# A change to a kernel

A Trainium2 kernel in Tile. Each change is traced through the code before it is run; then its result is given, and at the end why.

## The inputs

From the reference program:

~~~python
D_MODEL = 2048
BATCH = 1
SEQ = 256
DEPTH = 1
D_MIX = D_MODEL
D_RWKV = D_MIX // 2
RWKV_HEAD = 64
RWKV_HEADS = D_RWKV // RWKV_HEAD
D_POOL = D_MIX - D_RWKV
POOL_WINDOWS = (2, 4, 8, 16)
N_POOL_GROUPS = len(POOL_WINDOWS)
POOL_GROUP = D_POOL // N_POOL_GROUPS
DECAY_LORA = max(32, int(round(1.8 * D_RWKV ** 0.5 / 32)) * 32)
AAA_LORA = max(32, int(round(1.8 * D_RWKV ** 0.5 / 32)) * 32)
GATE_LORA = max(32, int(round(0.6 * D_RWKV ** 0.8 / 32)) * 32)
RWKV_SPLITS = (D_RWKV, 2 * D_RWKV, 3 * D_RWKV, 3 * D_RWKV + DECAY_LORA, 3 * D_RWKV + DECAY_LORA + AAA_LORA)
N_RWKV_COLS = 3 * D_RWKV + DECAY_LORA + AAA_LORA + GATE_LORA
D_IN = N_RWKV_COLS + D_POOL
D_FF = ((8 * D_MODEL // 3 + 255) // 256) * 256
CONV_WIDTH = 3
N_MOD = 6
RMS_EPS = 1e-6
GN_EPS = 64e-5
L2_EPS = 1e-12
ROPE_THETA = 500000.0
NORM_EPS = 1e-6
BLOCK = 128
MAX_POS_OFFSET = 1024
MLA_HEADS = D_MODEL // 128
MLA_NOPE = 128
MLA_ROPE = 64
MLA_V = 128
MLA_QK = MLA_NOPE + MLA_ROPE
def setup_inputs(seed=0):
    out = dict(first_inputs(seed))
    for name, value in second_inputs(seed + 1).items():
        if name != "x":
            out[name + "_2"] = value
    return out
def setup_inputs(seed=0):
    import zlib
    import numpy as np
    out = dict(_drawn_inputs(seed))
    spreads = {}
    factors = {'b_ada': 3.097,
     'w2': 2.704,
     'a0': 4.572,
     'ln_x_w': 4.393,
     'ln_x_b': 8.0,
     'pool_b': 8.0,
     'conv_b': 8.0,
     'g_pre_2': 4.044,
     'g_post_2': 5.399,
     'g_kv_2': 8.0}
    for name, (base, spread) in spreads.items():
        noise = np.random.default_rng([zlib.crc32(name.encode()), seed]).standard_normal(out[name].shape)
        drawn = base * np.exp(spread * noise) if base else spread * noise
        out[name] = jnp.asarray(drawn.astype(out[name].dtype))
    for name, factor in factors.items():
        out[name] = (out[name] * factor).astype(out[name].dtype)
    return out
~~~

## The kernel

This version passes the check below. Parts that the changes do not touch are left out, as marked.

~~~python
import math
from contextlib import ExitStack
import numpy as np
import concourse.bass as bass
import concourse.tile as tile
from concourse import mybir
from concourse._compat import with_exitstack
F32 = mybir.dt.float32
F32R = mybir.dt.float32r
I32 = mybir.dt.int32
AF = mybir.ActivationFunctionType
ALU = mybir.AluOpType
AX = mybir.AxisListType
PSUM = bass.MemoryType.PSUM
P = 128
T = 256
D = 2048
DR = 1024
DFF = 5632
NFF = DFF // P
EPS = 1e-6
GN_EPS = 64e-5
NEG = -1.0e30
TWO_PI = 2.0 * math.pi
WINDOWS = (2, 4, 8, 16)
ROPE_PERM = np.concatenate([np.arange(0, 16), np.arange(32, 48), np.arange(16, 32), np.arange(48, 64)])
_VEC = [
# ... lines 28 to 31 left out
VOFF = {}
# ... lines 33 to 36 left out
NV = _o
_CON = [("ident", 128), ("bones", 128), ("ones", 128), ("fm", 1), ("sm", 1), ("fd", 1), ("sd", 1), ("e16", 16), ("inv", 64), ("sel", 2)]
COFF = {}
# ... lines 40 to 43 left out
NC_ = _o
def _constants():
# ... lines 46 to 51 left out
    con[:, COFF["fm"]] = np.tile(np.concatenate([fq, fq])[ROPE_PERM], 2)
    con[:, COFF["sm"]] = np.tile(np.concatenate([-np.ones(32), np.ones(32)])[ROPE_PERM], 2)
    fq = 1.0 / (np.float32(500000.0) ** (np.arange(0, 32, 2, dtype=np.float32) / np.float32(32)))
    con[:, COFF["fd"]] = np.tile(np.concatenate([fq, fq]), 4)
    con[:, COFF["sd"]] = np.tile(np.concatenate([-np.ones(16), np.ones(16)]), 4)
# ... lines 57 to 84 left out
def _form_b(w, kt=8):
    k, n = w.shape
    w = w.reshape(k // (kt * P), kt, P, n // P, P).transpose(3, 0, 2, 1, 4)
    return np.ascontiguousarray(w).reshape(-1, P, kt * P)
def _form_a(w):
    k, n = w.shape
    w = w.reshape(k // 256, 2, P, n // 512, 512).transpose(3, 0, 2, 1, 4)
    return np.ascontiguousarray(w).reshape(-1, P, 1024)
def _in_pairs():
    r, k, v, lo, xg, po = 0, 1024, 2048, 3072, 3200, 3360
    out = [("l", 0, lo)]
    for g in range(2):
        out += [("k", j, k + P * j) for j in range(4 * g, 4 * g + 4)]
        out += [("r", j, r + P * j) for j in range(4 * g, 4 * g + 4)]
        if g == 0:
            out += [("x", 0, xg)]
        out += [("v", j, v + P * j) for j in range(4 * g, 4 * g + 4)]
    out += [("p", j, po + P * j) for j in range(8)]
    return [out[i:i + 2] for i in range(0, EARLY, 2)], [("y", 0, xg + P)] + out[EARLY:]
EARLY = 16
IN_PAIRS, IN_LATE = _in_pairs()
RESIDENT = 5
GROW_AT, ADA_BY = 4, 4
KEEP = 2200.0
FIRST = 6
# ... lines 110 to 124 left out
def _layout(i):
    i = {k: np.asarray(v) for k, v in i.items()}
    def col(v):
        return np.asarray(v).reshape(-1, P).T
    vec = np.zeros((P, NV), np.float32)
    def put(name, v, at=0):
        c = col(v)
        vec[:, VOFF[name] + at:VOFF[name] + at + c.shape[1]] = c
    put("c", i["c"])
    put("c2", i["c_2"])
# ... lines 135 to 147 left out
    w_in = i["w_in"][0]
    pairs = np.stack([np.concatenate([w_in[:, c:c + P] for _, _, c in p], 1) for p in IN_PAIRS])
    pairs = pairs.reshape(-1, 4, 4, P, 2, P).transpose(1, 0, 3, 4, 2, 5)
    two = i["w_in_2"][0]
# ... lines 152 to 186 left out
class Clock:
    LATENCY = 130.0
    TICK, BUSY = 10240 / 3, 3060
    def __init__(self):
        self.at = dict.fromkeys(("PE", "DVE", "ACT", "POOL", "SP"), 0.0)
        self.done, self.read = {}, {}
        self.columns = {}
        self.on = True
    @staticmethod
    def cells(ap):
        tag = ap.tensor.name.split("_")[0]
        row, n = ap.ap[0]
        p, c = divmod(ap.offset, row)
        e = c + sum((k - 1) * st for st, k in ap.ap[1:] if st > 0)
        for h in range(p // 64, (p + n - 1) // 64 + 1):
            for i in range(c // 64, e // 64 + 1):
                yield tag, h, i
    def when(self, *aps):
        return max(self.done.get(c, 0.0) for ap in aps for c in self.cells(ap))
    def cost(self, engine, op, out, ins):
        n = math.prod(out.shape[1:])
        if engine == "PE":
            if op == "transpose":
                return n * 2 / 2.4
            l = ins[0]
            if l.dtype == F32R:
                return n / 2.4 * (1 if n >= 256 else 4)
            if l.shape[0] <= 64 and l.shape[-1] <= 64:
                return 35 + 0.67 * n
            return max(n * 4 / 2.4, 200) / (4 if l.shape[-1] <= 32 else 1)
        if op == "tensor_reduce":
            n = math.prod(ins[0].shape[1:])
        if engine == "DVE":
            return 60 + n * (6.3 if op == "reciprocal" else 1.05)
        if engine == "ACT":
            return 80 + n * 0.83
        return 60 + n * 2.4
    def note(self, engine, op, a, k):
        ins = [x for x in list(a) + list(k.values()) if hasattr(x, "tensor")]
        out = k.get("out", a[0] if a else None)
        ins = [x for x in ins if x is not out]
        if "dma" in op:
            engine = "SP" if engine == "SP" else "DMA"
            start = self.at.get(engine, 0.0)
            if engine == "SP":
                cost, late = math.prod(out.shape) * 4 / 359.0, 2000.0
            else:
                start, cost, late = max(self.at.values()), 0.0, 3000.0
            ins = []
        else:
            start, cost, late = self.at[engine], None, self.LATENCY
        if "DRam" in type(out.tensor).__name__:
            return
        for x in ins:
            for c in self.cells(x):
                start = max(start, self.done.get(c, 0.0))
        oc = list(self.cells(out))
        for c in oc:
            start = max(start, self.read.get(c, 0.0), self.done.get(c, 0.0) if engine != "PE" else 0.0)
        if cost is None:
            cost = self.cost(engine, op, out, ins)
            if engine == "PE":
                i = int(start // self.TICK)
                if self.columns.get(i - 1, 0) < self.BUSY:
# ... lines 251 to 253 left out
        end = start + cost
        if engine in self.at:
            self.at[engine] = end
        for x in ins:
            for c in self.cells(x):
# ... lines 259 to 262 left out
class Engine:
    def __init__(self, clock, name, engine):
        self.clock, self.name, self.engine = clock, name, engine
    def __getattr__(self, op):
        f = getattr(self.engine, op)
        if not self.clock.on:
            return f
        def call(*a, **k):
            r = f(*a, **k)
            if self.clock.on:
                self.clock.note(self.name, op, a, k)
            return r
        return call
class Engines:
    def __init__(self, clock, nc):
        for n, e in (("vector", "DVE"), ("scalar", "ACT"), ("gpsimd", "POOL"), ("tensor", "PE"), ("sync", "SP")):
            setattr(self, n, Engine(clock, e, getattr(nc, n)))
class Kern:
    RAW, HI, LO = 5, 4, 4
    LEAD, AHEAD = 3, 4
    NSLOT = 37
    def __init__(self, ctx, tc, a, out):
        self.clock = Clock()
        self.nc, self.a, self.out = Engines(self.clock, tc.nc), a, out
        self.timed = []
        self.steps = None
        self.order = (0, 1)
        p = self.const = ctx.enter_context(tc.tile_pool(name="const", bufs=1))
        self.vec = p.tile([P, NV], F32, name="vec")
        self.con = p.tile([P, NC_], F32, name="con")
        self.cs = p.tile([P, 32], F32, name="cs")
        self.mcol = p.tile([P, 6, 16], F32, name="mcol")
        self.scb = p.tile([P, 2, 16], F32, name="scb")
        self.mu1 = p.tile([P, 27], F32, name="mu1")
        self.ka1 = p.tile([P, 8], F32, name="ka1")
        self.st = p.tile([P, 16], F32, name="st")
        self.ssq = p.tile([P, 2, 2, 4], F32, name="ssq")
        self.epsr = p.tile([P, 2], F32, name="epsr")
        self.slots = ctx.enter_context(tc.tile_pool(name="slots", bufs=1))
        self.free_list = list(range(self.NSLOT))
        self.stream = list(range(self.NSLOT, self.NSLOT + self.RAW + self.HI + self.LO))
        self.used = []
        self.held = {}
        self.who, self.own, self.mixers = None, {}, []
        self.ps = ctx.enter_context(tc.tile_pool(name="ps", bufs=1, space=PSUM))
        self.ring_m, self.ring_g = [0, 1, 2], [3, 4, 5, 6]
        self.dram = ctx.enter_context(tc.tile_pool(name="dram", bufs=1, space=bass.MemoryType.DRAM))
        self.gens = []
        self.late = []
        self.flags = set()
    def take(self, dt=F32, stream=False):
        pool = self.stream if stream else self.free_list
        i = pool.pop(0)
        who = "stream" if stream else self.who
        t = self.slots.tile([P, 1024], dt, tag=f"s{i}", bufs=1, name=f"s{i}")
        self.held[id(t)] = (t, i, who)
        self.own[who] = self.own.get(who, 0) + 1
        return t
    def give(self, *ts):
        for t in ts:
            _, i, who = self.held.pop(id(t))
            self.own[who] -= 1
            (self.stream if who == "stream" else self.free_list).append(i)
    def lend(self, n):
        a, b = (self.stream, self.free_list) if n > 0 else (self.free_list, self.stream)
        for _ in range(abs(n)):
            b.append(a.pop(0))
    def room(self):
        return len(self.free_list) - self.extra - sum(self.peak[g] - self.own.get(g, 0) for g in self.mixers if g != self.who)
    def v(self, name, j=0, n=1):
        o = VOFF[name] + j
        return self.vec[:, o:o + n]
    def c(self, name):
        o = COFF[name]
        return self.con[:, o:o + dict(_CON)[name]]
    def bank(self, i):
        return self.ps.tile([P, 512], F32, tag=f"b{i}", name=f"b{i}")
    def pm(self):
        self.ring_m.append(self.ring_m.pop(0))
        return self.bank(self.ring_m[-1])
    def pg(self):
        self.ring_g.append(self.ring_g.pop(0))
        return self.bank(self.ring_g[-1])
    def act(self, out, in_, func=AF.Copy, **k):
        return self.nc.scalar.activation(out=out, in_=in_, func=func, **k)
    def tt(self, out, a, b, op=ALU.mult, eng=None):
        return (eng or self.nc.vector).tensor_tensor(out=out, in0=a, in1=b, op=op)
    def ts(self, out, a, s1, s2=None, op0=ALU.mult, op1=None, eng=None):
        k = {} if op1 is None else {"op1": op1}
        return (eng or self.nc.vector).tensor_scalar(out=out, in0=a, scalar1=s1, scalar2=s2, op0=op0, **k)
    def stt(self, out, a, s, b, op0=ALU.mult, op1=ALU.mult):
        return self.nc.vector.scalar_tensor_tensor(out=out, in0=a, scalar=s, in1=b, op0=op0, op1=op1)
    def mm(self, out, lhsT, rhs, start=True, stop=True):
        return self.nc.tensor.matmul(out, lhsT, rhs, start=start, stop=stop, skip_group_check=True)
    def tr(self, out, in_):
        return self.nc.tensor.transpose(out, in_, self.c("ident"))
    def hl(self, hi, lo, src):
        self.act(hi, src)
        self.tt(lo, src, hi.bitcast(F32), ALU.subtract)
    def hl2(self, t, src):
        v = t.rearrange("p (k x t) -> p k x t", k=2, x=2)
        self.hl(v[:, :, 0], v[:, :, 1], src.rearrange("p (k t) -> p k t", k=2))
    def join(self, out, o):
        self.act(out, o[:, T:])
        self.tt(out, o[:, :T], out, ALU.add)
    def bg(self):
        for x in list(self.late):
            x[0] -= 1
            if x[0] <= 0:
                self.late.remove(x)
                x[1]()
        n = 0
        for g in list(self.gens):
            try:
                n += next(g) != "wait"
            except StopIteration:
                self.gens.remove(g)
                n += 1
            self.who = None
            if n == 2:
                return
    def drain(self, g):
        while g in self.gens:
            self.gens.remove(g)
            for _ in g:
                pass
    def drain_late(self):
        for x in list(self.late):
            x[1]()
        self.late = []
    def need(self, *names):
        return all(n in self.flags for n in names)
    def make_plan(self):
        a = self.a
        plan = []
        def ada(m, kind="ada"):
            src = a["w_ada"] if m < 6 else a["w_ada2"]
            mm = m if m < 6 else m - 6
            out = []
            for h in range(2):
                for k in range(16):
                    c0 = mm * D + h * 1024
                    out.append((kind, (m, h, k), src[k * P:(k + 1) * P, c0:c0 + 1024]))
            return out
        def mix(ws, extra, u=1):
            out, e = [], 0
            for i, w in enumerate(ws):
                out.append(w)
                while e < len(extra) and (i + 1) * len(extra) >= (e + u) * len(ws):
                    out += extra[e:e + u]
                    e += u
            return out + extra[e:]
        def ws(name, n, lo=0):
            return [("w", name, a[name][i]) for i in range(lo, lo + n)]
        def first2(p):
            return [p[0], p[2], p[1], p[3]] + p[4:]
        npair = len(IN_PAIRS)
        for n in range(4):
            e = [("ada0", (n, k), a["w_ada"][k * P:(k + 1) * P, 0:2 * D].rearrange(
# ... lines 422 to 426 left out
        plan += ws("wina", npair, 3 * npair)
        late = ws("winy", 2) + ws("win", 2 * (len(IN_LATE) - 1))
        e = ada(4, "adap") + ada(3, "adap") + ada(2, "adap")
        m = mix(late + ws("wout", 16), e, 2)
        self.hold = len(plan) + [x[1] for x in m].index("wout")
        plan += m + ws("wout", 16, 16)
        plan += mix(first2(ws("wup", 176)) + ws("wdn", 64), ada(5) + ada(7) + ada(6)) + ws("wdn", 24, 64)
        b = 0
        def w2(n):
            nonlocal b
            r = ws("win2", 2 * n, 2 * b)
            b += n
            return r
# ... lines 440 to 456 left out
    def _dma_to(self, n):
        while self.i_dma < min(n, len(self.plan)):
            kind, key, src = self.plan[self.i_dma]
            w = src.shape[-1]
            t = self.take(stream=kind != "ada0")
            dst = t[:, :w]
            if kind == "ada0":
                dst = t.rearrange("p (m c) -> p m c", m=2)
            self.nc.sync.dma_start(out=dst, in_=src)
            self.raws[self.i_dma] = t
            self.i_dma += 1
    def _prep_one(self):
        j = self.i_prep
        self._dma_to(j + 1)
        kind, key, src = self.plan[j]
        t = self.raws.pop(j)
        if kind == "ada":
            self._ada(key, t)
        elif kind == "adap":
            self._adap(key, t)
        elif kind == "ada0":
            self._ada0(key, t)
        else:
            w = src.shape[-1]
            h = self.take(F32R, True)
            l = self.take(F32R, True)
            self.act(h[:, :w], t[:, :w])
            self.tt(l[:, :w], t[:, :w], h[:, :w].bitcast(F32), ALU.subtract)
            self.ready.append((key, h, l))
            self.give(t)
        self.i_prep += 1
        n = j + 1
        w = m = 0
        while n < len(self.plan):
            if self.plan[n][0] == "ada0":
                m += 1
            else:
                w += 1
            if w > self.lim or m > 8:
                break
            n += 1
        self._dma_to(n)
    def prefetch(self, n):
        while len(self.ready) < n and self.i_prep < len(self.plan):
            if self.i_prep >= self.hold and self.plan[self.i_prep][0] == "adap":
                break
            self._prep_one()
    def ada_step(self):
        for _ in range(2):
            if self.plan[self.i_prep][0] == "adap":
                self._prep_one()
    def next(self, name, lead=None, keep=False):
        if not keep:
            self.give(*self.used)
            self.used = []
        self.prefetch((self.lead if lead is None else lead) + 1)
        key, h, l = self.ready.pop(0)
        assert key == name, (key, name)
        self.used += [h, l]
        return h, l
    def _ada(self, key, t):
        m, h, k = key
        c = self.cs[:, (0 if m < 6 else 16) + k:(0 if m < 6 else 16) + k + 1]
        if k == 0:
            self.acc = self.take()
            self.ts(self.acc, t, c)
        else:
            self.stt(self.acc, t, c, self.acc, ALU.mult, ALU.add)
        self.give(t)
        if k == 15:
            acc = self.acc
            if m in (2, 5, 8):
                r = self.row[m, h] = self.take()
                src = self.a["brow"][m // 3:m // 3 + 1, h * 1024:(h + 1) * 1024]
                self.nc.scalar.dma_start(out=r, in_=src.to_broadcast([P, 1024]))
                self.late.append([3, lambda: self._ada_row(m, h, acc)])
            else:
                self.late.append([3, lambda: self._ada_col(m, h, acc)])
    def row_sums(self, pieces, first, last):
        if first:
            self.asum = self.bank(7)
        for i, (w, t) in enumerate(pieces):
            for q in range(2):
                g = 32 * (2 * i + q)
                self.mm(self.asum[g:g + 32], w, t[:, q * 512:(q + 1) * 512], first, last)
    def row_done(self):
        self.fin()
        r = self.ar[:, 512:]
        self.act(r, self.asum)
        return r
    def fin(self):
        f, self.pending = self.pending, None
        if f:
            f()
    def _adap(self, key, t):
        m, h, k = key
        if k % 2 == 0:
            self.even = t
            return
        if k == 1:
            self.acc, self.begun = None, False
        at = self.clock.at
        if at["DVE"] < at["PE"]:
            for i, p in ((k - 1, self.even), (k, t)):
                c = self.cs[:, i:i + 1]
                if self.acc is None:
                    self.acc = self.take()
                    self.ts(self.acc, p, c)
                else:
                    self.stt(self.acc, p, c, self.acc, ALU.mult, ALU.add)
        else:
            w = lambda k: self.ar[:, 32 * k:32 * k + 32]
            self.row_sums([(w(k - 1), self.even), (w(k), t)], not self.begun, k == 15 and self.acc is None)
            self.begun = True
        self.give(self.even, t)
        if k < 15:
            return
        if self.acc is not None:
            self.row_sums([(self.c("ones")[:, :32], self.acc)], not self.begun, True)
            self.give(self.acc)
        s = self.row_done()
        if m == 2:
            r = self.row[m, h] = self.take()
            src = self.a["brow"][0:1, h * 1024:(h + 1) * 1024]
            self.nc.scalar.dma_start(out=r, in_=src.to_broadcast([P, 1024]))
            def fin():
                for n in range(2):
                    o = self.pg()
                    self.mm(o, self.cA[:, 640 + n * P:640 + (n + 1) * P], s)
                    sl = slice(n * 512, (n + 1) * 512)
                    self.tt(r[:, sl], o, r[:, sl], ALU.add)
        else:
            def fin():
                o = self.pg()
                for j in range(4):
                    self.mm(o[:, 2 * j:2 * j + 2], s[:, j * P:(j + 1) * P], self.c("sel"))
                i = m - 1
                v = lambda x: x.rearrange("p (q j) -> p j q", q=2)
                self.tt(v(self.mcol[:, i, 8 * h:8 * h + 8]), o[:, 0:8].rearrange("p (j q) -> p j q", q=2),
                        v(self.v("bm", 16 * i + 8 * h, 8)), ALU.add)
        self.pending = fin
        self.timed.append((self.clock.when(s), lambda: self.pending is fin and self.fin()))
    def _ada0(self, key, t):
        n, k = key
        c = self.cs[:, k:k + 1]
        if k == 1:
            self.acc = t
            self.ts(t, t, c)
        elif k in (4, 7, 10, 12, 14):
            self.stt(self.acc, t, c, self.acc, ALU.mult, ALU.add)
            self.give(t)
        else:
            self.pair.append((self.ar[:, 32 * k:32 * k + 32], t))
            if len(self.pair) == 2:
                self.row_sums(self.pair, k == 2, k == 15)
                self.give(*[t for _, t in self.pair])
# ... lines 613 to 615 left out
    def grow(self, n):
        self.row_sums([(self.c("ones")[:, :32], self.acc)], False, True)
        self.give(self.acc)
        r = self.row_done()
        o = self.bank(7)
        for j in range(4):
            self.mm(o[:, 2 * j:2 * j + 2], r[:, j * P:(j + 1) * P], self.c("sel"))
# ... lines 623 to 636 left out
        return h, l
    def _ada_col(self, m, h, acc):
        o = self.pg()
        for j in range(8):
            self.mm(o[:, j:j + 1], acc[:, j * P:(j + 1) * P], self.c("ones")[:, 0:1])
        i = {0: 0, 1: 1, 3: 2, 4: 3, 6: 4, 7: 5}[m]
        self.tt(self.mcol[:, i, 8 * h:8 * h + 8], o[:, 0:8], self.v("bm", 16 * i + 8 * h, 8), ALU.add)
        self.give(acc)
    def _ada_row(self, m, h, acc):
        r = self.row[m, h]
        for n in range(2):
            o = self.pg()
            self.mm(o, self.c("ones"), acc[:, n * 512:(n + 1) * 512])
            sl = slice(n * 512, (n + 1) * 512)
            self.tt(r[:, sl], o, r[:, sl], ALU.add)
        self.give(acc)
    def form_b(self, name, nk, x):
        o = self.pm()
# ... lines 655 to 665 left out
    def prods_b(self, o, wh, wl, x, ks, nk, order=(0, 1)):
        for i, h in enumerate(order):
            for n, (kk, k) in enumerate(ks):
                s = slice(kk * P, (kk + 1) * P)
                f = k == 0 and i == 0
                e = k == nk - 1 and i == len(order) - 1
                if h == 0:
                    self.mm(o, wh[:, s], x(k), f, e)
                else:
                    self.mm(o[:, T:], wl[:, s], x(k)[:, :T], f, e)
    def prods_b2(self, o, wh, wl, x, ks, nk, h):
        for kk, k in ks:
            s = slice(kk * P, (kk + 1) * P)
            if h == 0:
                self.mm(o, wh[:, s], x(k), k == 0, False)
            else:
                self.mm(o[:, T:], wl[:, s], x(k)[:, :T], False, k == nk - 1)
    def form_b2(self, name):
# ... lines 684 to 711 left out
        for k2 in range(8):
            make(k2)
            if k2 > 1 and k2 < 6:
                w[k2 // 2 - 1, k2 % 2] = self.next(name, 0, k2 > 2)
        self.give(rt)
# ... lines 717 to 729 left out
    def piece_a(self, o, wh, wl, xh, xl, k0, nk, part=(0, 1), halves=(0, 1)):
        for kk in part:
            k = k0 + kk
            s = slice(kk * 512, (kk + 1) * 512)
            f, e = k == 0, k == nk - 1
            for t in halves:
                ts_ = slice(t * P, (t + 1) * P)
                self.mm(o[t], xh(k)[:, ts_], wh[:, s], f, False)
                self.mm(o[t], xl(k)[:, ts_], wh[:, s], False, False)
                self.mm(o[t], xh(k)[:, ts_], wl[:, s], False, e)
    def finish_a(self, name, o, xh, xl, nk, gate, stats, turn=None):
# ... lines 741 to 747 left out
        for i in range(4):
# ... lines 749 to 751 left out
            if i == 1:
                self.drain_late()
            if i == 3 and turn:
                turn(0)
        gate(1)
# ... lines 757 to 759 left out
    def form_a(self, name, nk, xh, xl):
        o = [self.pm(), self.pm()]
        for q in range(nk // 2):
            wh, wl = self.next(name)
            self.piece_a(o, wh, wl, xh, xl, 2 * q, nk)
            if q < nk // 2 - 1:
                self.bg()
        return o
    @staticmethod
    def by4(ts):
        return lambda k: ts[k // 4][:, (k % 4) * T:(k % 4 + 1) * T]
    @staticmethod
    def by2(ts):
        return lambda k: ts[k // 2][:, (k % 2) * 512:(k % 2 + 1) * 512]
    @staticmethod
    def halves(x):
        return (lambda k: x(k)[:, :T]), (lambda k: x(k)[:, T:])
    @staticmethod
    def at4(ts):
        return lambda k: ts[k // 4][:, (k % 4) * T:(k % 4 + 1) * T]
    def rstd(self, dst, ss, n, eps_col=0):
        self.ts(dst, ss, 1.0 / n, EPS, ALU.mult, ALU.add)
        self.act(dst, dst, AF.Sqrt)
        self.nc.vector.reciprocal(dst, dst)
# ... lines 784 to 799 left out
    def diag(self, rs, tt):
        if tt == 0:
            self.dia = self.take()
        self.ts(self.dia[:, tt * P:(tt + 1) * P], self.c("ident"), rs[:, tt:tt + 1])
    def spread(self):
        o = self.pg()
        for tt in range(2):
            sl = slice(tt * P, (tt + 1) * P)
            self.mm(o[:, sl], self.c("ones"), self.dia[:, sl])
        self.give(self.dia)
        return o[:, :T]
    def run(self):
        nc, a = self.nc, self.a
        self.row = {}
        self.make_plan()
        x = [[self.take() for _ in range(2)] for _ in range(2)]
        nc.sync.dma_start(out=self.vec, in_=a["vec"])
        for tt in range(2):
            for h in range(2):
                nc.sync.dma_start(out=x[tt][h], in_=a["x"][tt, :, h * 1024:(h + 1) * 1024])
        nc.sync.dma_start(out=self.con, in_=a["con"])
        self._dma_to(8)
        self.act(self.cs, self.v("c", 0, 32), AF.Silu)
        mu = self.v("mu", 0, 27)
        self.ts(self.mu1, mu, -1.0, 1.0, ALU.mult, ALU.add)
        self.ts(self.ka1, self.v("ka", 0, 8), -1.0, 1.0, ALU.mult, ALU.add)
        nc.gpsimd.memset(self.epsr[:, 0:1], GN_EPS)
        nc.gpsimd.memset(self.epsr[:, 1:2], 0.0)
        self.grown = set()
        self.pair = []
        self.ar = self.take()
        self.act(self.ar[:, :512].rearrange("p (k r) -> p k r", k=16), self.cs[:, 0:16].unsqueeze(2).to_broadcast([P, 16, 32]))
        for _ in range(4):
            self._prep_one()
        rs = self.st[:, 8:10]
        junk = self.take()
        for tt in range(2):
            for h in range(2):
                self.act(junk, x[tt][h], AF.Square, accum_out=self.st[:, 2 * tt + h:2 * tt + h + 1])
        self.give(junk)
        self.tt(rs, self.st[:, 0:4:2], self.st[:, 1:4:2], ALU.add)
        self.rstd(rs, rs, D)
        for tt in range(2):
            for h in range(2):
                if h:
                    self.act(x[tt][h], x[tt][h], AF.Copy, scale=rs[:, tt:tt + 1])
                else:
                    self.ts(x[tt][h], x[tt][h], rs[:, tt:tt + 1])
        self.xT = [self.take() for _ in range(4)]
        for n in range(4):
            for i in range(2):
                o = self.pg()
                for kk in range(2):
                    for tt in range(2):
                        c = (n % 2) * 512 + (2 * i + kk) * P
                        self.tr(o[:, kk * T + tt * P:kk * T + (tt + 1) * P], x[tt][n // 2][:, c:c + P])
                self.act(self.xT[n][:, i * 512:(i + 1) * 512], o)
        self.give(*x[0], *x[1])
        acc = [self.bank(i) for i in range(RESIDENT)]
        spill = {}
        hh, hl = [], []
        while 0 not in self.grown:
            self._prep_one()
        nxt = self.grow(0)
        for n in range(4):
            (h, l), nxt = nxt, None
            if n == 3:
                self.mix_start()
            for i, pair in enumerate(IN_PAIRS):
                wh, wl = self.next("wina", min(self.lead, 2))
                res = i < RESIDENT
                o = acc[i] if res else self.pm() if n == 3 else self.bank(5 + i % 2)
                for t in range(len(pair)):
                    for j in range(4):
                        s = slice((4 * t + j) * P, (4 * t + j + 1) * P)
                        x = slice(j * T, (j + 1) * T)
                        oo = o[:, t * T:(t + 1) * T]
                        self.mm(oo, wh[:, s], h[:, x], (n == 0 or not res) and j == 0 and t == 0, False)
                        self.mm(oo, wh[:, s], l[:, x], False, False)
                        self.mm(oo, wl[:, s], h[:, x], False, (n == 3 or not res) and j == 3)
                if not res:
                    k = i - RESIDENT
                    if n == 0 and k % 2 == 0:
                        spill[k // 2] = self.take()
                    sp = spill[k // 2][:, k % 2 * 512:k % 2 * 512 + 512]
                    if n == 0:
                        self.act(sp, o)
                    else:
                        self.tt(sp, sp, o, ALU.add)
                    o = sp
                if n == 3:
                    if i < len(IN_PAIRS) - 1:
                        self.prefetch(3)
                    for t, (c, j, _) in enumerate(pair):
                        self.mix_in(c, j, o[:, t * T:(t + 1) * T])
                    if not res:
                        if k % 2 or i == len(IN_PAIRS) - 1:
                            self.give(spill.pop(k // 2))
                        for g in list(self.gens):
                            if g[0] <= self.clock.at["PE"]:
                                self.step(g)
                if i == GROW_AT and n < 3:
                    while n + 1 not in self.grown:
                        self._prep_one()
                    nxt = self.grow(n + 1)
            hh.append(h)
            hl.append(l)
        self.run_mix(hh, hl)
        self.block_ffn()
        self.block_two()
    def mod_affine(self, g, sc, sh):
        self.stt(self.scb[:, 0], self.mcol[:, sc], 1.0, self.v(g, 0, 16), ALU.add, ALU.mult)
        return self.scb[:, 0], self.mcol[:, sh]
    def rope_tables(self):
        nc = self.nc
        pt = self.take(I32)
        posi = pt[:, :T]
        self.rope = {}
        nc.gpsimd.dma_start(out=posi, in_=self.a["pos"].to_broadcast([P, T]))
        ws = self.take()
        pos, ang, k = (ws[:, i * T:(i + 1) * T] for i in range(3))
        nc.vector.tensor_copy(pos, posi)
        self.give(pt)
        yield
        tabs = self.take()
        c1 = 6.28125
        c2 = float(np.float32(np.round((TWO_PI - c1) * 2 ** 21) / 2 ** 21))
        c3 = float(np.float32(TWO_PI - c1 - c2))
        t = [tabs[:, i * T:(i + 1) * T] for i in range(4)]
        self.rope = {"m": t[0:2], "d": t[2:4]}
        for n, f in (("m", "fm"), ("d", "fd")):
            r = self.rope[n][1]
            self.ts(ang, pos, self.c(f))
            self.ts(k, ang, 1.0 / TWO_PI, 12582912.0, ALU.mult, ALU.add)
            yield
            self.ts(k, k, -12582912.0, None, ALU.add)
            self.stt(r, k, -c1, ang, ALU.mult, ALU.add)
            yield
            self.stt(r, k, -c2, r, ALU.mult, ALU.add)
            self.stt(r, k, -c3, r, ALU.mult, ALU.add)
            yield
            self.ts(r, r, -3.1415925, 3.1415925, ALU.max, ALU.min)
            yield
        self.give(ws)
        for co, si in self.rope.values():
            self.act(co, si, AF.Sin, scale=0.5)
# ... lines 946 to 952 left out
    def shifted(self, dst, o, m, n=P):
        self.act(dst, o[:n, :T], AF.Copy, scale=self.mu1[:n, m:m + 1])
        self.stt(dst[:, 1:T], o[:n, 0:T - 1], self.v("mu", m)[:n], dst[:, 1:T], ALU.mult, ALU.add)
    def mix_start(self):
# ... lines 957 to 967 left out
        self.extra = 9
        self.gens += [[0.0, self.rwkv(g), g] for g in range(2)]
    def mix_in(self, n, j, o):
        if n == "l":
            self.shifted(self.xa, o, 24)
            self.act(self.thx[:64], self.xa[:64], AF.Tanh)
            self.flags.add("lora")
        elif n == "x":
            self.shifted(self.sg0, o, 25)
            self.act(self.sg0, self.sg0, AF.Sigmoid)
        elif n == "y":
            self.shifted(self.sg1, o, 26, 32)
            self.act(self.sg1, self.sg1, AF.Sigmoid)
            self.flags.add("g")
        elif n == "p":
            if j == 0:
                self.pw = self.take()
                self.extra -= 1
            if j % 4 == 0:
                self.mix[2 + j // 4] = self.take()
                self.extra -= 1
            g = j // 2
            z = self.mix[2 + j // 4][:, (j % 4) * T:(j % 4 + 1) * T]
            if j % 2 == 0:
                while self.pooled < g:
                    x = next(x for x in self.timed if x[1] is self.mixing)
                    self.timed.remove(x)
                    x[1]()
                self.nc.gpsimd.dma_start(
                    out=self.pw[:, 512:].rearrange("p (c d) -> p c d", c=2),
                    in_=self.a["pw"][g].rearrange("(c p) d -> p c d", p=P))
            self.pool_sums(z, self.pw, j % 2, o, g)
            if j % 2:
                self.mixing = lambda: self.pool_mix(g)
                self.timed.append((self.clock.when(z), self.mixing))
        else:
            if j % 4 == 0:
                self.rkv[n, j // 4] = self.take()
                self.extra -= 1
            dst = self.rkv[n, j // 4][:, (j % 4) * T:(j % 4 + 1) * T]
            self.shifted(dst, o, {"r": 0, "k": 8, "v": 16}[n] + j)
            self.flags.add((n, j))
# ... lines 1010 to 1033 left out
    def schedule(self, fill, done=False):
        while self.gens or done and fill:
            now = self.clock.at["PE"]
            x = next((x for x in self.timed if x[0] <= now), None)
            if x:
                self.timed.remove(x)
                x[1]()
                continue
            keep = fill and now - self.filled > KEEP
            if not keep and any(self.step(g) for g in sorted(self.gens, key=lambda g: g[0]) if g[0] <= now):
                continue
            if fill:
                r = next(fill, "end")
                self.filled = self.clock.at["PE"]
                if r == "end":
                    fill = None
                if r != "wait":
                    continue
            for x in sorted(self.gens + self.timed, key=lambda x: x[0]):
                if x in self.timed:
                    self.timed.remove(x)
                    x[1]()
                    break
                if self.step(x):
                    break
            else:
                raise RuntimeError("nothing can go on")
        return fill
    def step(self, g):
        c = self.clock
        self.who = g[2]
        c.last = 0.0
        r = next(g[1], "end")
        self.who = None
        if r == "end":
            self.gens.remove(g)
            self.mixers.remove(g[2])
        elif r == "wait":
            return False
        elif r != "go":
            g[0] = r or c.last
        return True
    def run_mix(self, hh, hl):
# ... lines 1077 to 1086 left out
        self.timed = []
        self.clock.on = False
        self.hold = len(self.plan)
        self.lend(-3)
        self.lim, self.lead = self.RAW, self.LEAD
# ... lines 1092 to 1095 left out
        self.mixers_out(h, l)
        self.give(self.row.pop((2, 0)), self.row.pop((2, 1)))
    def split_mix(self, half):
        h, l = ([self.take(F32R), self.take(F32R)] for _ in range(2))
        for i in range(2):
            m = self.mix[2 * half + i]
            self.hl(h[i], l[i], m)
            self.give(m)
        return h, l
    def pools_out(self):
        while self.pooled < 4 or self.room() < 3:
            yield "wait"
        h, l = self.split_mix(1)
        xh, xl = self.by4(h), self.by4(l)
        self.part = []
        self.hold = len(self.plan)
        for n in range(4):
            while self.room() < 1:
# ... lines 1114 to 1129 left out
    def load_x(self, n):
        x = self.take()
        self.x.append(x)
        for tt in range(2):
            self.nc.scalar.dma_start(out=x[:, tt * 512:(tt + 1) * 512], in_=self.a["x"][tt, :, n * 512:(n + 1) * 512])
# ... lines 1135 to 1149 left out
    def row_rstd(self, dst, tt):
        dst = dst[:, tt:tt + 1]
        self.nc.vector.tensor_reduce(out=dst, in_=self.ssq[:, 0, tt], axis=AX.X, op=ALU.add)
        self.rstd(dst, dst, D)
    def warm(self, f):
        self.act(self.st[:, 15:16], self.c("ones")[:, 0:1], f)
# ... lines 1156 to 1178 left out
    def add_part(self, n):
        r = self.row[2, n // 2][:, (n % 2) * 512:(n % 2 + 1) * 512]
        p, x = self.part[n], self.x[n]
        pv = p.rearrange("p (t c) -> p t c", t=2)
        self.tt(pv, pv, r.unsqueeze(1).to_broadcast([P, 2, 512]))
        self.tt(x, x, p, ALU.add)
        self.give(p)
    def turn_soon(self, x, n):
        self.late.append([2, lambda: self.turn(x[n], n, self.scale)])
# ... lines 1188 to 1216 left out
    def head_sums(self, sq, **k):
        o = self.pg()
        for jj in range(4):
            self.mm(o[32 * jj:32 * jj + 32, :T], self.c("bones")[:, 48:80], sq[:, jj * T:(jj + 1) * T])
        self.act(sq[:, :T], o[:, :T], AF.Sqrt, **k)
    def by_heads(self, x, r):
        for i in range(4):
            o = self.pg()[:, :T]
            g = slice(32 * i, 32 * i + 32)
            self.mm(o, self.cA[g, 896:1024], r[g])
            xi = x[:, i * T:(i + 1) * T]
            self.tt(xi, xi, o)
    def rwkv(self, g):
# ... lines 1230 to 1235 left out
        J = [4 * g + jj for jj in range(4)]
        q4 = lambda t: [t[:, i * T:(i + 1) * T] for i in range(4)]
        h2 = lambda t: [t[:, i * 512:(i + 1) * 512] for i in range(2)]
        while g and (self.room() < 4 or self.own.get(0, 0) < 5):
            yield "wait"
        lw = self.take()
        nc.scalar.dma_start(out=lw[:65, :512], in_=self.a["w2e"][:, 512 * g:512 * (g + 1)])
        nc.scalar.dma_start(out=lw[64:128, 512:], in_=self.a["a2"][:, 512 * g:512 * (g + 1)])
        yield
        while not self.need("lora"):
            yield "wait"
        sig = self.take()
# ... lines 1248 to 1263 left out
        small = self.const.tile([P, 48], F32, name=f"dec{g}")
# ... lines 1265 to 1279 left out
        self.tt(dec[:, :, 0:3], last[:, :, 0:3], ec[:, :, 1:4])
        while not self.need(*[("k", j) for j in J]):
            yield "wait"
        kT = self.rkv["k", g]
# ... lines 1284 to 1315 left out
        yield
        while not self.need(*[("r", j) for j in J]):
            yield "wait"
        rT = self.rkv["r", g]
# ... lines 1320 to 1325 left out
        yield
        while g and self.room() < 3:
            yield "wait"
        self.peak[g] = max(self.peak[g], 8)
        tok = {}
        def to_tok(n, src):
            tok[n] = self.take()
            for b in range(2):
                o = self.pg()
                for jj in range(4):
                    self.tr(o[:, jj * P:(jj + 1) * P], src(jj, b))
                if b:
                    self.act(h2(tok[n])[b], o)
                else:
                    nc.vector.tensor_copy(h2(tok[n])[b], o)
# ... lines 1341 to 1351 left out
        Q = [(b, jj, p, q) for b in range(2) for jj in range(4) for q in range(2) for p in range(2)]
        R = [slice(0, 64), slice(64, 128)]
# ... lines 1354 to 1370 left out
        def pairs(lhs, outs):
            for b in range(2):
                oo = [self.pg(), self.pg()]
                for b_, jj, p, q in Q:
                    if b_ == b:
                        c = 2 * b + q
                        self.mm(oo[p][R[q], jj * P:(jj + 1) * P].rearrange("p (x s) -> p x s", x=2), ch(lhs, jj, c)[R[p]], arc(jj, c)[R[p]])
                for p in range(2):
                    ov = oo[p].rearrange("p (u x s) -> p u x s", u=4, x=2)
                    for dst, x, m in outs:
                        self.tt(four(dst, 8 * p + 4 * b), ov[:, :, x], mb(m))
                yield
        nc.vector.tensor_copy(mc, self.c("e16").unsqueeze(1).to_broadcast([P, 16, 16]))
        def rows(s0, s1):
            for s in range(s0, s1):
                nc.vector.stream_shuffle(sh.rearrange("p u j -> p (u j)"), mc.rearrange("p u j -> p (u j)"),
                                         [16 * (i // 16) + s for i in range(32)])
                w = s + 1
                self.tt(pr[:, :, :w], sh[:, :, :w], a16[:, :, s:s + 1].to_broadcast([P, 16, w]))
                self.tt(mc[:, :, :w], mc[:, :, :w], pr[:, :, :w], ALU.add)
        early = g and self.room() < 6
        if early:
            for s in range(0, 15, 3):
# ... lines 1394 to 1400 left out
        self.give(bt)
        if not early:
            rows(0, 2)
        akT, rkT = self.take(), self.take()
# ... lines 1405 to 1407 left out
        self.give(hat)
        if not early:
            rows(2, 4)
        yield
# ... lines 1412 to 1414 left out
        M = self.take()
# ... lines 1416 to 1423 left out
        def each(lhs, rhs, done):
            for p in range(2):
# ... lines 1426 to 1432 left out
                if p == 0:
                    t = self.clock.last
                    yield "go"
            yield t
# ... lines 1437 to 1445 left out
        self.peak[g] = 12
        while not self.need(*[("v", j) for j in J]):
            yield "wait"
        vT = self.rkv["v", g]
# ... lines 1450 to 1469 left out
        PT = self.take()
        for q in range(2):
# ... lines 1472 to 1477 left out
            if q == 0:
                yield
        self.give(tok.pop("a"))
        yield
        Uu = self.take()
# ... lines 1483 to 1492 left out
        S = self.take()
# ... lines 1494 to 1523 left out
        Y = self.take()
# ... lines 1525 to 1576 left out
    def block_ffn(self):
# ... lines 1578 to 1584 left out
        def split(i):
            if i < 44:
                parts[i] = self.take(F32R), self.take(F32R)
                self.hl(*parts[i], act[i % 11])
                if i >= 33:
                    self.give(act[i % 11])
        def ending(o, y, j, i):
# ... lines 1592 to 1603 left out
            if i:
# ... lines 1605 to 1607 left out
                self.give(y)
        def step(odd):
            if odd:
                now[0] += 1
            for t in list(tails):
                if t[0] % 2 == odd and t[1] < now[0]:
                    t[0] += 1
                    t[1] = now[0]
                    if next(t[2], "end") == "end":
                        tails.remove(t)
# ... lines 1618 to 1665 left out
        def stats(tt):
            sl = slice(tt, tt + 1)
            vw = self.st[:, 0:2]
            nc.vector.tensor_reduce(out=vw, in_=self.ssq[:, :, tt], axis=AX.X, op=ALU.add)
            v, w, e = vw[:, 0:1], vw[:, 1:2], self.st[:, 2:3]
            self.ts(e, v, EPS / D, EPS * EPS, ALU.mult, ALU.add)
            self.stt(w, w, 1.0 / D, e, ALU.mult, ALU.add)
            nc.vector.reciprocal(w, w)
            self.act(rs[:, sl], w, AF.Sqrt)
            self.diag(rs, tt)
            self.rstd(self.rf[:, sl], v, D)
# ... lines 1677 to 1680 left out
    def rotate(self, z, n, np_, k=1):
        co, si = self.rope[n]
        t = self.take()
        sw = t[:np_, :k * T]
        self.nc.vector.stream_shuffle(sw, z, [(i + 16) % 32 for i in range(32)])
        kv = lambda x: x.rearrange("p (k t) -> p k t", k=k)
        bc = lambda x: x[:np_].unsqueeze(1).to_broadcast([np_, k, T])
        self.tt(kv(z), kv(z), bc(co))
        self.tt(kv(sw), kv(sw), bc(si))
        self.tt(z, z, sw, ALU.add)
        self.give(t)
    def block_two(self):
# ... lines 1693 to 1697 left out
        xs = self.dram.tile([4, P, 1024], F32, name="xs")
        def residual(n):
            x, y = self.x[n], self.y[n]
            for tt in range(2):
                sl = slice(tt * 512, (tt + 1) * 512)
                self.act(x[:, sl], y[:, sl], AF.Copy, scale=self.rf[:, tt:tt + 1])
            nc.scalar.dma_start(out=xs[n], in_=x)
            self.give(x, y)
# ... lines 1706 to 1715 left out
        kpe = self.const.tile([P, T], F32, name="kpe")
# ... lines 1717 to 1771 left out
        for q in range(2):
            V = []
# ... lines 1774 to 1802 left out
        def first(j):
            t = ts[j] = self.take()
            for i in range(2):
                o = self.form_b("win2", 16, x)
                self.bg()
                ti = t[:, i * T:(i + 1) * T]
                self.join(ti, o)
                self.act(ti, ti, AF.Sigmoid)
            o = self.form_b("wmp", 16, mp)
            self.bg()
            self.join(t[:, 512:768], o)
            self.tt(t[:, 512:768], t[:, 512:768], t[:, 0:T])
# ... lines 1815 to 1851 left out
            def gate(tt):
                self.act(junk[:, tt * 512:(tt + 1) * 512], o[tt], AF.Square, accum_out=self.ssq[:, 0, tt, n:n + 1])
                self.tt(xo[tt][n // 2][:, c], o[tt], gg[n // 2][:, c])
# ... lines 1855 to 1877 left out
    def giver(self, *ts):
        self.give(*ts)
        return
        yield
    def place(self, xs, h):
        t = self.by2(xs)(h)
        return t[:, :T], t[:, T:]
# ... lines 1885 to 1953 left out
    def mla(self, h, qq, kn, vm, kpe, z, oh, ol):
        i, p = h % 2, h % 2
        kh = kn[:, (h % 4) * T:(h % 4 + 1) * T]
        r = slice(64 * p, 64 * p + 64)
        ops = [(qq[:, i * T:(i + 1) * T], kh), (qq[r, 512:768], kpe[r])]
        v = lambda t: vm[:, t * 512 + (h % 4) * P:t * 512 + (h % 4 + 1) * P]
        return self.attend([(ops, v, self.msk[0])], 192.0 ** -0.5, self.at4(z)(h), oh, ol)
    def dil(self, h, qs, V, zd, oh, ol):
        parts = []
        for g in range(3):
            n = (h % 4) * 3 + g
            v = lambda t, n=n: V[n // 4][:, t * 512 + (n % 4) * P:t * 512 + (n % 4 + 1) * P]
            parts.append(([(qs[g][:, 0:T], qs[g][:, T:512])], v, self.msk[1 + g]))
        return self.attend(parts, 128.0 ** -0.5, self.at4(zd)(h), oh, ol)
def build(nc, aps, out):
    with tile.TileContext(nc) as tc:
        with ExitStack() as ctx:
            k = Kern(ctx, tc, aps, out)
            with tc.manual_schedule():
                k.run()
    return k
def kernel(**inputs):
    import concourse.bacc as bacc
    from concourse.bass_utils import run_bass_kernel_spmd
    arrays = _layout(inputs)
    nc = bacc.Bacc("TRN2", target_bir_lowering=False, num_devices=1)
    aps = {n: nc.dram_tensor("in_" + n, v.shape, mybir.dt.from_np(v.dtype), kind="ExternalInput").ap()
           for n, v in arrays.items()}
    out = nc.dram_tensor("out_x", (T, D), F32, kind="ExternalOutput").ap()
    build(nc, aps, out)
    r = run_bass_kernel_spmd(nc, [{"in_" + n: v for n, v in arrays.items()}], core_ids=[0])
    return np.asarray(r.results[0]["out_x"]).reshape(1, T, D)
~~~

## The check

Each version is built for the chip and then run in the instruction-level simulator with its race detector on. The run must end, and the outputs must be finite and agree with the reference within bounds. A version can fail by a data race, a semaphore race, a deadlock, NaN or inf, wrong values, a read of memory that it has not written, or a refusal by the build. The simulator fills memory that was never written with NaN and refuses most reads of bytes that still belong to an earlier tile. Tile gives a tile its slot at its first write; tiles of one tag take their slots in the order in which the code first writes them, while other ready work may be reordered; a deadlock over slots is found when the kernel is built. The race detector takes semaphore waits and drains, with what follows from them, as order. Queue order serves between TensorE's matmuls and transposes, except in the row-tile case below; on another engine it does not order a compute instruction's write after an earlier compute instruction's read, whatever the distance. It also counts as data races, when nothing orders them, two engines on one PSUM bank and 32-partition quadrant, reads included; two matmuls from different row tiles of one tiling mode into one bank and quadrant; and two Pool instructions in which different Q7 cores both read or both write the same 16 partitions, the cores being counted from each operand's start partition. A wait on an engine's compute instruction covers its earlier compute instructions. Most reads of SBUF or PSUM bytes last written under another tensor's name are refused, padding included.

## Change 1, to the kernel above

~~~diff
--- before.py
+++ after.py
@@ -855,7 +855,7 @@
                         self.tr(o[:, kk * T + tt * P:kk * T + (tt + 1) * P], x[tt][n // 2][:, c:c + P])
                 self.act(self.xT[n][:, i * 512:(i + 1) * 512], o)
         self.give(*x[0], *x[1])
-        acc = [self.bank(i) for i in range(RESIDENT)]
+        acc = [self.bank(i) for i in [3, 4, 0, 1, 2][:RESIDENT]]
         spill = {}
         hh, hl = [], []
         while 0 not in self.grown:
@@ -892,12 +892,11 @@
                         self.prefetch(3)
                     for t, (c, j, _) in enumerate(pair):
                         self.mix_in(c, j, o[:, t * T:(t + 1) * T])
-                    if not res:
-                        if k % 2 or i == len(IN_PAIRS) - 1:
-                            self.give(spill.pop(k // 2))
-                        for g in list(self.gens):
-                            if g[0] <= self.clock.at["PE"]:
-                                self.step(g)
+                    if not res and (k % 2 or i == len(IN_PAIRS) - 1):
+                        self.give(spill.pop(k // 2))
+                    for g in list(self.gens) if i else []:
+                        if g[0] <= self.clock.at["PE"]:
+                            self.step(g)
                 if i == GROW_AT and n < 3:
                     while n + 1 not in self.grown:
                         self._prep_one()
~~~

### Trace

1. The hunks.
- Hunk 1: `acc` moves from banks 0..4 to `[3, 4, 0, 1, 2]`. So `acc[0]`=b3, `acc[1]`=b4, `acc[2]`=b0, `acc[3]`=b1 and `acc[4]`=b2. It touches PSUM tags b0..b4 of pool `ps` (`bufs=1`).
- Hunk 2a: the `give(spill.pop(k // 2))` condition is merged into one line. It touches SBUF tags `s{i}`.
- Hunk 2b: the loop over `self.gens` leaves `if not res`. At n == 3 it now runs for every i ≥ 1, not only for i ≥ 5. It touches whatever `rwkv(0)` and `rwkv(1)` emit: `pg()` banks from `ring_g` = [3,4,5,6], and `take()` slots.

2. The pairs. `EARLY` = 16 gives 8 pairs. The order of `out` is l, k0..k3, r0..r3, x, v0..v3, k4, k5.
- Pair 0 is (l,k0), pair 1 (k1,k2), pair 2 (k3,r0), pair 3 (r1,r2), pair 4 (r3,x).
- Pair 5 is (v0,v1), pair 6 (v2,v3), pair 7 (k4,k5).
- i = 0..4 are resident. i = 5..7 spill, with k = 0, 1, 2.

3. Hunk 2a by hand.
- i = 0..4: `not res` is false, so `k` is not evaluated.
- i = 5: k = 0, no give. i = 6: k = 1, `spill.pop(0)`. i = 7: last pair, `spill.pop(1)`.
- These are the same two gives at the same trips as before.

4. Hunk 1 at entry. Do the new `acc` tiles meet the transposes?
- The `xT` loop calls `pg()` 8 times and uses b3, b4, b5, b6, b3, b4, b5, b6. Each tile is read by `self.act(self.xT[n][...], o)` before the `acc` line.
- The set of tags in `acc` is still b0..b4. Only the order of first write changes: b3 at n = 0, i = 0, then b4, b0, b1, b2.
- `acc[0]` takes slot b3 at its first matmul, after the release of the seventh transpose tile. That release depends only on an earlier ScalarE copy, so no cycle forms.

5. Accumulation flags. The start flag is `(n == 0 or not res) and j == 0 and t == 0`, once per bank.
- The Trainium skill, "PSUM — Partial Sum Buffer", states that a first matmul clears the written-bits of the whole bank on the quadrants it writes, and that later matmuls overwrite where the bit is clear and add where it is set.
- At n = 0, t = 0 clears the bank and t = 1, j = 0 overwrites columns 256..511. Later trips add.
- This holds for any bank number, provided no other group starts in that bank before the last read of `acc[i]`.

6. Other bank users during n = 0..2.
- Spill pairs use `self.bank(5 + i % 2)`, which is b6, b5, b6.
- `row_sums` and the printed part of `grow` use b7.
- `pg()` in `_adap`'s `fin` or `_ada_col` would hit b3 or b4 while they are live. Those banks were live through n = 0..2 in the passing order too, with the same instruction sequence, and the first trip at which code differs is n = 3, i = 1. The rest of `grow` is left out.

7. When each accumulator dies at n = 3. The last read of `acc[i]` is in `mix_in`, at trip i.
- `shifted` reads `o` once with `self.act` and once with `self.stt`. All pair kinds l, k, r, x go through it, and nothing keeps `o` afterwards.
- New last reads: b3 at i = 0, b4 at i = 1, b0 at i = 2, b1 at i = 3, b2 at i = 4.
- In the old order b3 and b4 lived until i = 3 and 4.

8. Hunk 2b, the main suspicion: can a generator's `pg()` write a bank whose accumulator is still open?
- The steps start at i = 1, after `self.mix_in(...)` of pair 1, because of `if i else []`.
- By then both b3 and b4 have had their last read in program order. At i = 0 b4 is still open, and that trip is skipped.
- b5 and b6 were last read at n = 2 by `self.tt(sp, sp, o, ALU.add)`. At n == 3 spill pairs use `self.pm()` instead.
- So all four `ring_g` banks are free from i = 1 on. A new tile of tag b3 waits on the release of `acc[0]`, which depends on the earlier act and stt. The wait orders the TensorE write after both reads, and it points backwards in program order, so it forms no deadlock.

9. The `pm()` ring, [0,1,2]. At n == 3 it is called at i = 5, 6, 7 and gives b0, b1, b2, or a rotation of them.
- All three accumulators in b0..b2 are finished at i = 4.
- The printed `rwkv` helpers `head_sums`, `by_heads`, `to_tok` and `pairs` call only `pg()`. `pm()` appears in `form_a` and `form_b`, which are not reached from the printed `rwkv` lines. The body of `each` is partly left out.

10. Do early steps read data not yet written?
- First step of g = 0, at i = 1 if `0.0 <= at["PE"]`: `lw = self.take()` and two DMAs into `lw[:65, :512]` and `lw[64:128, 512:]`, which have disjoint columns. Then `yield`.
- At most one `step` per generator runs per trip, and only if `g[0] <= at["PE"]`. `need("lora")` was set at i = 0, so from i = 2 the `sig` stage can proceed on `xa` and `thx[:64]`, both written in `mix_in("l")`.
- `kT` waits on `need(("k", j))` for j = 0..3, complete at i = 2. r0..r3 are complete at i = 4, and v0..v3 at i = 6.
- Each flag is added after `shifted` has written its slice, so these reads follow their writes.
- g = 1 holds at `while g and (self.room() < 4 or self.own.get(0, 0) < 5)`, and later needs k4..k7, of which k6 and k7 arrive in the late list.
- The stage bodies between yields are left out.

11. A `pg()` tile held across a yield. Between steps the main loop at n == 3 writes `acc[i]` (b0..b2) or `pm()` banks, never `ring_g`, in the printed lines. In this loop `prefetch(3)` stops before the first `adap` items, whose `fin` takes one `pg()` tile and reads it at once. In the printed `pairs`, both tiles are read before `yield`.

12. SBUF slots. `take()` pops from `free_list`, and an empty list would stop the build.
- g = 0 gets up to four more steps earlier, while `hh`, `hl`, two spill tiles, `ar` and the `rkv` tiles are held.
- The held count cannot be formed: `mix_start`, `grow` and `peak` are left out.
- g = 1 is gated by `room()`, which subtracts `extra` = 9 and the peak of the other mixer. g = 0's takes over these steps are the ones it made at i = 5..7 and later, when more `rkv` tiles were held.

13. Knock-on effects. The earlier steps shift `clock.at`, which changes the DVE/PE choice in `_adap` and the order in `schedule`.
- Both `_adap` paths sum the same terms, with `begun` setting the start flag once in b7.
- Tile derives the waits from the new program order.

14. Weighing. No fault follows from the printed lines.
- The riskiest new access is a generator's `pg()` matmul into b3 or b4 at n = 3, i ≥ 1. It is closed by the order `[3, 4, 0, 1, 2]` together with `if i else []` and the position of the loop after `mix_in`.
- The residual risks lie in unseen lines: first slot exhaustion or a slot cycle from the shifted schedule, found at build, then an ungated read inside an `rwkv` stage.
- The forecast is a pass.

Verdict before the run: it passes the check (chance of passing: 80 in 100).

### Result

The version read memory that it had not written, or went out of bounds.

~~~text
RuntimeError: Attempt to read data for psum tensor b7_5317 (id: 215) accessed memory that's potentially conflicting with
  - b7_4291 (line 339, 
~~~

## Trying a fix

The refused read is of PSUM tile `b7_5317`; the bytes still belong to `b7_4291`, whose quoted line 339 is the `return` of `bank`. The message is cut there. Likely reader: `self.act(r, self.asum)` in `row_done`, which reads 128 partitions. `row_sums` writes two 32-partition groups per piece. When `_adap` picks VectorE for all eight pairs, `begun` stays false and only `(ones, acc)` is summed: partitions 0 to 63 are written, 64 to 127 never. Step 13 missed this. The likely trigger is the loop moved to `for g in list(self.gens) if i else []:`, whose earlier steps shift `clock.at`. A repair must give every sum one two-piece write. Sending the last pair to TensorE if none went before does so in one line. `grow` is safe: `_ada0` sums two-piece pairs first.

~~~diff
--- before.py
+++ after.py
@@ -557,5 +557,5 @@
             self.acc, self.begun = None, False
         at = self.clock.at
-        if at["DVE"] < at["PE"]:
+        if at["DVE"] < at["PE"] and (k < 15 or self.begun):
             for i, p in ((k - 1, self.even), (k, t)):
                 c = self.cs[:, i:i + 1]
~~~

At k = 15 with `begun` false, the pair now starts all four 32-partition groups, and the `acc` piece adds to the first two, as in mixed sums that already occur. `row_done` then reads only bytes written under its own tile. No tile or slot is added; four matmuls replace two VectorE operations. The remaining risk is a second fault from the earlier generator steps, in left-out stages or the shifted schedule, hidden by this refusal. A pass is likelier than not. Chance of passing: 82 in 100.

The patched version passed the check.

The pass confirms the cause: the patch acts only where `k` reaches 15 with `begun` false and VectorE chosen, so the failing build had such a half. It cures the fault in the simulator; the patched version was not run on a chip. It gives up VectorE for that pair alone, and both hunks stay. No run tested either hunk alone, so which one shifted the clock is unproven. The printed lines show no second place to mend. The try's "must" is too strict: zeros written to partitions 64 to 127 under the same tile would also fill what `row_done` reads.

## Why change 1 failed

The deciding rule is the check's: most reads of SBUF or PSUM bytes last written under another tensor's name are refused, and this one was. `row_done` reads all 128 partitions, and of the calls printed only a two-piece call of `row_sums` writes partitions 64 to 127 of that tile. Before the change no printed line guaranteed such a call; the clock evidently sent at least one pair per half to TensorE.

A chip would be harmed (not run). The Trainium skill, "PSUM — Partial Sum Buffer", states that bytes a matmul does not write keep their old data. `fin` must add partitions 64..127, since the odd pieces' sums land there; this is inferred, because the contents of `sel` and `cA` are left out.

The trace in hindsight. Step 13 reached the place and closed it wrongly: "Both `_adap` paths sum the same terms, with `begun` setting the start flag once in b7." It checked terms and flags, and assumed every mix of paths fills `self.asum`. The case with no TensorE pair was never worked by hand, although the gap is printed. Whether the clock reaches it depends partly on omitted lines, so it belonged first among the risks in step 14. That step's "The residual risks lie in unseen lines" is false: this one lies in `_adap`, `row_sums` and `row_done`, which are printed.

Step 4 miscounts: in the order b3, b4, b5, b6, b3, the last b3 tile is the fifth, not "the seventh transpose tile". Two smaller slips change nothing here: in step 11, `fin` takes two `pg()` tiles in turn when `m == 2`; in step 12, `extra` starts at 9 and falls by one with each `rkv` take, and `room()` subtracts the other mixer's peak less what it already owns.

The slot exhaustion and ungated `rwkv` read that step 14 named do not appear in the patched version, which keeps both hunks of change 1. Its pass also agrees with the bank argument of steps 7 to 9, in the simulator only.

To carry over. When a change shifts a build-time clock that picks between two code paths, work the extreme cases by hand, all one path and all the other. For each, compare the bytes written under a tile, partitions and columns alike, with the bytes later read from it.
